# A change to a kernel

A Trainium2 kernel in raw Bass. Each change is traced through the code before it is run; then its result is given, and at the end why.

## The inputs

From the reference program:

~~~python
D_MODEL = 1024
BATCH = 1
SEQ = 512
DEPTH = 2
D_MIX = D_MODEL
A_WIDTH = D_MIX // 2
B_WIDTH = D_MIX - A_WIDTH
A_HEADS = 4
A_HEAD_DIM = A_WIDTH // A_HEADS
CHUNK = 128
B_HEADS = 4
B_VAL_DIM = B_WIDTH // B_HEADS
B_KEY_DIM = B_VAL_DIM // 2
QK_WIDTH = B_HEADS * B_KEY_DIM
GATE_RANK = 16
GATE_NORMALIZER = 16.0
N_IN = 2 * A_WIDTH + 2 * QK_WIDTH + 2 * B_WIDTH + 2 * GATE_RANK
D_FF = 2816
CONV_WIDTH = 3
EPS = 1e-6
kernel_name = "hybrid_gmlp_gla_convffn_encoder"
_drawn_inputs = setup_inputs
def setup_inputs(seed: int = 0) -> dict:
    key = jax.random.key(seed)
    ks = jax.random.split(key, 20)
    f32 = jnp.float32
    nrm = lambda k, shape, scale: jax.random.normal(k, shape, f32) * scale
    return {
        "x": nrm(ks[0], (BATCH, SEQ, D_MODEL), 1.0),
        "g_mix": 1.0 + nrm(ks[1], (DEPTH, D_MODEL), 0.02),
        "w_in": nrm(ks[2], (DEPTH, D_MODEL, N_IN), D_MODEL ** -0.5),
        "w_s": nrm(ks[3], (DEPTH, A_HEADS, CHUNK, CHUNK), CHUNK ** -0.5),
        "b_s": 1.0 + nrm(ks[4], (DEPTH, A_HEADS, CHUNK), 0.1),
        "ln_g": 1.0 + nrm(ks[5], (DEPTH, A_HEADS, A_HEAD_DIM), 0.02),
        "ln_b": nrm(ks[6], (DEPTH, A_HEADS, A_HEAD_DIM), 0.02),
        "w_gate_f": nrm(ks[7], (DEPTH, GATE_RANK, QK_WIDTH), GATE_RANK ** -0.5),
        "b_gate_f": nrm(ks[8], (DEPTH, QK_WIDTH), 0.1),
        "w_gate_b": nrm(ks[9], (DEPTH, GATE_RANK, QK_WIDTH), GATE_RANK ** -0.5),
        "b_gate_b": nrm(ks[10], (DEPTH, QK_WIDTH), 0.1),
        "g_gla": 1.0 + nrm(ks[11], (DEPTH, B_HEADS, B_VAL_DIM), 0.02),
        "w_out": nrm(ks[12], (DEPTH, D_MIX, D_MODEL), D_MIX ** -0.5),
        "g_ffn": 1.0 + nrm(ks[13], (DEPTH, D_MODEL), 0.02),
        "w_up": nrm(ks[14], (DEPTH, D_MODEL, 2 * D_FF), D_MODEL ** -0.5),
        "conv_w": nrm(ks[15], (DEPTH, CONV_WIDTH, 2 * D_FF), CONV_WIDTH ** -0.5),
        "conv_b": nrm(ks[16], (DEPTH, 2 * D_FF), 0.02),
        "w_down": nrm(ks[17], (DEPTH, D_FF, D_MODEL), D_FF ** -0.5),
        "g_final": 1.0 + nrm(ks[18], (D_MODEL,), 0.02),
    }
def setup_inputs(seed=0):
    import zlib
    import numpy as np
    out = dict(_drawn_inputs(seed))
    spreads = {}
    factors = {'ln_g': 4.7,
     'ln_b': 4.745,
     'b_gate_f': 3.6,
     'b_gate_b': 3.343,
     'g_gla': 5.315,
     'g_ffn': 2.988,
     'conv_b': 3.093,
     'g_final': 2.906}
    for name, (base, spread) in spreads.items():
        noise = np.random.default_rng([zlib.crc32(name.encode()), seed]).standard_normal(out[name].shape)
        drawn = base * np.exp(spread * noise) if base else spread * noise
        out[name] = __import__('jax').numpy.asarray(drawn.astype(out[name].dtype))
    for name, factor in factors.items():
        out[name] = (out[name] * factor).astype(out[name].dtype)
    return out
~~~

## The kernel

This version passes the check below. Parts that the changes do not touch are left out, as marked.

~~~python
from contextlib import ExitStack
import concourse.bass as bass
from concourse import mybir
F32 = mybir.dt.float32
F32R = mybir.dt.float32r
U32 = mybir.dt.uint32
ALU = mybir.AluOpType
AXIS = mybir.AxisListType
ACT = mybir.ActivationFunctionType
P = 128
D, S, DEPTH = 1024, 512, 2
KT = D // P
CH = S // P
HEADS, DK = 4, 64
RANK = 16
DFF = 2816
FT = DFF // P
FULL_PARTS = 2
LAST_TILES = FT - FULL_PARTS * KT
EPS = 1e-6
RING = 4
SLAB = KT * P
N_K, N_Q, N_VB, N_VA, N_U, N_G, N_OUT = 0, 2, 4, 8, 12, 16, 20
N_FFN = N_OUT + KT
PART = 3 * KT
N_LAST = N_FFN + FULL_PARTS * PART
NS = N_LAST + 2 * LAST_TILES + KT
assert NS % RING == 0 and N_FFN % RING == 0 and N_LAST % RING == 0 and LAST_TILES % 2 == 0
HALVES = (slice(0, S // 2), slice(S // 2, S))
H = S // 2
KP = KT // 2
QUADS = KT // RING
# ... lines 33 to 45 left out
def encoder(nc, xT, slabs, rank_w, gate_w, gate_b, spatial_w, spatial_b, ln_gb, gains, gla_gain, conv, consts, outT):
    with ExitStack() as ctx:
        def sb(name, shape, dt=F32):
            return ctx.enter_context(nc.sbuf_tensor(name, shape, dt))
        def sem(name):
            return ctx.enter_context(nc.semaphore(name))
# ... lines 52 to 54 left out
        feat_hi = sb("feat_hi", [P, 4 * S], F32R)
        feat_lo = sb("feat_lo", [P, 4 * S], F32R)
        with nc.sbuf_tensor("u", [P, 4 * S], F32) as u:
            pass
        feat2_hi = sb("feat2_hi", [P, 4 * S], F32R)
        with nc.sbuf_tensor("va", [P, 4 * S], F32) as va:
            pass
        feat2_lo = sb("feat2_lo", [P, 4 * S], F32R)
        w_raw = sb("w_raw", [P, RING * SLAB])
        w_hi = sb("w_hi", [P, RING * SLAB], F32R)
# ... lines 65 to 68 left out
        t_hi = sb("t_hi", [P, KP * 3 * H], F32R)
        t_lo = sb("t_lo", [P, KP * 3 * H], F32R)
        sb("arena_last", [P, 3 * S])
        sum_s2 = sb("sum_s2", [P, SLAB])
# ... lines 73 to 76 left out
        RW = KT * 2 * RANK
# ... lines 78 to 86 stand in the diff
        consts_sb = sb("consts_sb", [P, 2 * P])
# ... lines 88 to 101 left out
        ident, after = (consts_sb[:, i * P:(i + 1) * P] for i in range(2))
        def slot(i, n=1):
            return arena[:, i * S:(i + n) * S]
# ... lines 105 to 114 left out
        sq = [slot(12 + i) for i in range(8)]
        vb = [slot(16 + t) for t in range(4)]
# ... lines 117 to 123 stand in the diff
        y = [bank[:, :] for bank in side_banks]
        silu_of = [y[0], y[2]]
        gated = [y[1], y[3]]
# ... lines 127 to 140 left out
        def rank_of(L):
            raw = rank_raw[:, bass.ds(L * RW, RW)].rearrange("p (k r) -> p k r", k=KT)
# ... lines 143 to 146 left out
        raw_part = [[sem(f"raw_part{j}_{part}") for part in range(2)] for j in range(2)]
        hi_part = [sem(f"hi_part{j}") for j in range(2)]
        lo_part = [sem(f"lo_part{j}") for j in range(2)]
# ... lines 150 to 155 stand in the diff
        side_ready = sem("side_ready")
# ... lines 157 to 187 left out
        feat_hi_done, feat_ready = sem("feat_hi_done"), sem("feat_ready")
        x_done = sem("x_done")
        y_ready, centre_done, taps_done = sem("y_ready"), sem("centre_done"), sem("taps_done")
        silu_done, gated_done = sem("silu_done"), sem("gated_done")
# ... lines 192 to 198 stand in the diff
        waits_passed = sem("waits_passed")
        NF = KT + FT
        NX = 4 * KT
        NY = 2 * FT
        def on_its_own(eng):
# ... lines 204 to 211 stand in the diff
            eng.dma_start(x[:, first * S:(first + n) * S].rearrange("p (k s) -> p k s", k=n),
# ... lines 213 to 215 left out
        def _(sp):
            def load_slab(L, q, j):
                sp.wait_ge(lo_done, L * NS + q * RING + (j + 1))
                sp.dma_start(w_raw[:, j * SLAB:(j + 1) * SLAB],
                             slabs[bass.ds(L * NS + q * RING + j, 1), :, :].rearrange("o p n -> (o p) n")
                             ).then_inc(raw_loaded[j], 16)
# ... lines 222 to 238 left out
            with sp.Fori(0, DEPTH) as L:
# ... lines 240 to 242 left out
                with sp.If(L < 1):
# ... lines 244 to 246 left out
                    sp.dma_start(gate_b_sb[:, :], gate_b).then_inc(vec_loaded, 16)
                for dst, src in (
                        (gate_sb[:, :], gate_w[bass.ds(L, 1), :, :].rearrange("o p n -> (o p) n")),
                        (spatial_sb[:, :], spatial_w[bass.ds(L, 1), :, :].rearrange("o p n -> (o p) n")),
# ... lines 251 to 259 stand in the diff
                sp.dma_start(outT[first * P:(first + n) * P, w].rearrange("(k p) s -> p k s", p=P),
                             slot(12 + first, n).rearrange("p (k s) -> p k s", k=n)[:, :, w]
# ... lines 262 to 267 left out
        def _(pool):
# ... lines 269 to 284 left out
            def low_slabs(L, first, end):
                with pool.Fori(L * (NS // RING) + first // RING, L * (NS // RING) + end // RING) as q:
                    for j in range(RING):
                        pool.wait_ge(hi_done, q * RING + (j + 1))
                        low(j, raw(j)).then_inc(lo_done, 1)
# ... lines 290 to 318 stand in the diff
        def _(act):
            def split_hi(j):
                w = slice(j * SLAB, (j + 1) * SLAB)
                act.activation(w_hi[:, w], w_raw[:, w], ACT.Copy).then_inc(hi_done, 1)
# ... lines 323 to 325 left out
            def gain_hi(m, r):
                act.activation(xg_hi[:, bass.ds(m * S, S)], x[:, bass.ds(m * S, S)], ACT.Copy,
                               scale=gains_sb[:, bass.ds(r * KT + m, 1)]).then_inc(xg_hi_done, 1)
# ... lines 329 to 390 left out
            with act.Fori(0, DEPTH) as L:
# ... lines 392 to 528 left out
                def up_quad(slab, tile, feat):
                    for b in range(2):
                        f = L * FT + tile + b
                        for v in range(2):
# ... lines 533 to 536 left out
                            act.activation(z[j], y[j], ACT.Identity,
                                           scale=conv_sb[:, bass.ds(coef + 1, 1)],
                                           bias=conv_sb[:, bass.ds(coef + 3, 1)]).then_inc(centre_done, 1)
                            act.wait_ge(raw_loaded[j], 16 * (L * (NS // RING)) + 4 * slab + 32)
                            split_hi(j)
                            if v == 0:
                                act.wait_ge(taps_done, f * 4 + 2)
                                act.activation(silu_of[b], z[j], ACT.Silu).then_inc(silu_done, 1)
# ... lines 545 to 617 stand in the diff
                    with act.If(L * NS + (slab + m + RING) < DEPTH * NS):
                        act.wait_ge(raw_loaded[j], 16 * (L * (NS // RING)) + 4 * slab + 16 * (m // RING) + 32)
# ... lines 620 to 639 stand in the diff
                act.activation(ln_std[:, 0:1], ones[:, 0:1], ACT.Sqrt)
# ... lines 641 to 665 left out
        def _(dve):
# ... lines 667 to 706 left out
            with dve.Fori(0, DEPTH) as L:
# ... lines 708 to 883 left out
                def up_quad(slab, tile, feat, feat_lo_of):
# ... lines 885 to 888 left out
                    for b in range(2):
                        f = L * FT + tile + b
                        for v in range(2):
# ... lines 892 to 900 left out
                            for tap, to, of in ((0, z[j][:, 1:S], y[j][:, 0:S - 1]),
                                                (2, z[j][:, 0:S - 1], y[j][:, 1:S])):
                                dve.scalar_tensor_tensor(out=to, in0=of,
                                                         scalar=conv_sb[:, bass.ds(coef + tap, 1)], in1=to,
                                                         op0=ALU.mult, op1=ALU.add).then_inc(taps_done, 1)
                                dve.wait_ge(taps_done, f * 4 + (2 * v + tap // 2 + 1))
# ... lines 907 to 914 stand in the diff
                    def taps(b, v):
                        j = 2 * b + v
                        coef = ((f + b) * 2 + v) * 4
                        dve.wait_ge(centre_done, (f + b) * 2 + v + 1)
                        dve.wait_ge(y_ready, (f + b) * 2 + v + 1)
                        for tap, to, of in ((0, z[j][:, 1:S], y[j][:, 0:S - 1]),
                                            (2, z[j][:, 0:S - 1], y[j][:, 1:S])):
                            dve.scalar_tensor_tensor(out=to, in0=of,
                                                     scalar=conv_sb[:, bass.ds(coef + tap, 1)], in1=to,
                                                     op0=ALU.mult, op1=ALU.add).then_inc(taps_done, 1)
                            dve.wait_ge(taps_done, (f + b) * 4 + (2 * v + tap // 2 + 1))
# ... lines 926 to 945 stand in the diff
                    dve.tensor_tensor(t1, gated[0][:, H:S], even_copy, ALU.subtract).then_inc(t_done, 1)
                    taps(1, 0)
# ... lines 948 to 1032 stand in the diff
                def last_down(m):
                    add_to_x(L * NS + (m + N_LAST + 2 * LAST_TILES), m, m % RING)
# ... lines 1035 to 1090 left out
        def _(pe):
# ... lines 1092 to 1132 left out
            for L in range(DEPTH):
# ... lines 1134 to 1314 left out
                with pe.Fori(0, KT // RING) as q:
                    for j in (1, 2, 3):
# ... lines 1317 to 1319 left out
                        if j == 1:
                            project_pair(feat, KT, (feat_ready, L * NF))
                        else:
                            project(j, feat)
# ... lines 1324 to 1330 stand in the diff
                            pe.wait_ge(ssq_added, (L * 2 + 2) * KT)
# ... lines 1332 to 1346 left out
                def unit(bank, slot_of, pairs, moving, first):
                    for k in pairs:
                        for r in range(2):
                            a = slot_of * SLAB + r * (SLAB // 2) + k * P
                            xh, xl = moving(k)
                            out = acc[bank][:, r * H:(r + 1) * H]
                            pe.matmul(out, w_hi[:, a:a + P], xh, start=(first and k == 0 and r == 0), stop=False,
                                      skip_group_check=True)
                            pe.matmul(out, w_hi[:, a:a + P], xl, start=False, stop=False, skip_group_check=True)
                            last = pe.matmul(out, w_lo[:, a:a + P], xh, start=False, stop=(k == KP - 1),
                                             skip_group_check=True)
                    return last
# ... lines 1359 to 1368 left out
                b11, t1, b21, b22 = part_of(0, 0), part_of(0, 1), part_of(1, 0), part_of(1, 1)
# ... lines 1370 to 1426 stand in the diff
                    tiles = KT if part < FULL_PARTS else LAST_TILES
                    slab = N_FFN + part * PART
# ... lines 1429 to 1499 left out
    slabs = []
# ... lines 1501 to 1507 left out
        for first in range(0, FT, KT):
# ... lines 1509 to 1517 left out
    slabs = np.stack(slabs)
# ... lines 1519 to 1547 left out
~~~

## The check

Each version is built for the chip and then run in the instruction-level simulator with its race detector on. The run must end, and the outputs must be finite and agree with the reference within bounds. A version can fail by a data race, a semaphore race, a deadlock, NaN or inf, wrong values, a read of memory that it has not written, or a refusal by the build. The simulator fills memory that was never written with NaN and refuses most reads of bytes that still belong to an earlier tile.

## Change 1, to the kernel above

~~~diff
--- before.py
+++ after.py
@@ -78,9 +78,9 @@
         rank_split = sb("rank_split", [P, KT * P], F32R)
         gate_sb = sb("gate_sb", [P, 4 * P])
         gate_b_sb = sb("gate_b_sb", [P, DEPTH * 4])
-        spatial_sb = sb("spatial_sb", [P, HEADS * P])
-        spatial_b_sb = sb("spatial_b_sb", [P, HEADS * P])
-        ln_sb = sb("ln_sb", [P, 2 * HEADS * P])
+        mixer_sb = sb("mixer_sb", [P, 4 * HEADS * P])
+        spatial_sb, spatial_b_sb = mixer_sb[:, 0:HEADS * P], mixer_sb[:, HEADS * P:2 * HEADS * P]
+        ln_sb = mixer_sb[:, 2 * HEADS * P:4 * HEADS * P]
         gains_sb = sb("gains_sb", [P, (2 * DEPTH + 1) * KT])
         gla_sb = sb("gla_sb", [P, DEPTH * HEADS])
         conv_sb = sb("conv_sb", [P, DEPTH * FT * 8])
@@ -117,7 +117,8 @@
         mt = vb
         state = arena[:, 20 * S:23 * S].rearrange("p (s d r e) -> p s d r e", s=3, d=2, r=2)
         z = [slot(i) for i in range(4)]
-        sum_s1, sum_s4 = slot(4, 2), slot(6, 2)
+        sum_s4, sum_s1 = mixer_sb[:, 0:SLAB], mixer_sb[:, SLAB:2 * SLAB]
+        second_raw = {1: slot(4, 2), 3: slot(6, 2)}
         t_raw, even_copy = slot(20, 2), slot(22)[:, 0:H]
         acc = [ctx.enter_context(nc.psum_tensor(f"acc{i}", [P, S], F32)) for i in range(RING)]
         side_banks = [ctx.enter_context(nc.psum_tensor(f"side{i}", [P, S], F32)) for i in range(RING)]
@@ -150,6 +151,7 @@
         gains_loaded, par_loaded = sem("gains_loaded"), sem("par_loaded")
         rank_loaded, vec_loaded = sem("rank_loaded"), sem("vec_loaded")
         raw_loaded = [sem(f"raw_loaded{i}") for i in range(RING)]
+        second_loaded = {j: sem(f"second_loaded{j}") for j in (1, 3)}
         hi_done, lo_done = sem("hi_done"), sem("lo_done")
         group_used = sem("group_used")
         acc_ready = sem("acc_ready")
@@ -192,7 +194,8 @@
         final_done, out_stored = sem("final_done"), sem("out_stored")
         half_ready, x_half_done = sem("half_ready"), sem("x_half_done")
         sq_half_done, ssq_half_done = sem("sq_half_done"), sem("ssq_half_done")
-        hi_sum, lo_sum, sum_done = sem("hi_sum"), sem("lo_sum"), sem("sum_done")
+        hi_sum, lo_sum = sem("hi_sum"), sem("lo_sum")
+        sum_done, sum_done_pool = sem("sum_done"), sem("sum_done_pool")
         unit_done, unit_added = sem("unit_done"), sem("unit_added")
         even_copied, t2_done, t_done = sem("even_copied"), sem("t2_done"), sem("t_done")
         t_hi_done, t_ready = sem("t_hi_done"), sem("t_ready")
@@ -204,8 +207,10 @@
             eng.sem_inc(waits_passed, 1)
         def raw(j):
             return w_raw[:, j * SLAB:(j + 1) * SLAB]
-        def quad_at(L, part, g):
-            return L * (FULL_PARTS * QUADS) + part * QUADS + g, part * PART + (N_FFN + 2 * KT + g * RING)
+        def raw_of(g, j):
+            return second_raw[j] if g and j in second_raw else raw(j)
+        def quads_at(L, part):
+            return L * FULL_PARTS + part, part * PART + (N_FFN + 2 * KT)
         def load_x(eng, g):
             first, n = X_GROUPS[g][0], len(X_GROUPS[g])
             rows = xT[first * P:(first + n) * P, :].rearrange("(k p) s -> p k s", p=P)
@@ -251,9 +256,31 @@
                         (spatial_b_sb[:, :], spatial_b[bass.ds(L, 1), :].broadcast_to([P, HEADS * P])),
                         (ln_sb[:, :], ln_gb[bass.ds(L, 1), :].broadcast_to([P, 2 * HEADS * P]))):
                     sp.dma_start(dst, src).then_inc(par_loaded, 16)
-                with sp.Fori(1, NS // RING) as q:
+                def load_groups(first, end):
+                    with sp.Fori(first, end) as q:
+                        for j in range(RING):
+                            load_slab(L, q, j)
+                def load_second_quad(part):
+                    _, slab = quads_at(L, part)
+                    n = L * NS + slab + RING
+                    def load(j, done):
+                        sp.dma_start(raw_of(1, j), slabs[bass.ds(n + j, 1), :, :].rearrange("o p n -> (o p) n")
+                                     ).then_inc(done, 16)
+                    for j in second_raw:
+                        load(j, second_loaded[j])
                     for j in range(RING):
-                        load_slab(L, q, j)
+                        sp.wait_ge(lo_done, n + j + 1)
+                        if j in second_raw:
+                            sp.sem_inc(raw_loaded[j], 16)
+                        else:
+                            load(j, raw_loaded[j])
+                before = 1
+                for part in range(FULL_PARTS):
+                    second = (quads_at(0, part)[1] + RING) // RING
+                    load_groups(before, second)
+                    load_second_quad(part)
+                    before = second + 1
+                load_groups(before, NS // RING)
             def store(half, first, n):
                 w = HALVES[half]
                 sp.wait_ge(final_done, half * KT + first + n)
@@ -290,29 +317,51 @@
             def low(slot_of, source):
                 w = slice(slot_of * SLAB, (slot_of + 1) * SLAB)
                 return pool.tensor_tensor(w_lo[:, w], source, w_hi[:, w].bitcast(F32), ALU.subtract)
-            def low_quad(L, part, g):
-                n, slab = quad_at(L, part, g)
-                pool.wait_ge(hi_sum, 3 * n + 1)
+            def low_quads(L, part):
+                m, slab = quads_at(L, part)
+                n = L * NS + slab
+                pool.wait_ge(hi_sum, 6 * m + 1)
                 low(0, raw(0)).then_inc(lo_sum, 1)
-                pool.wait_ge(hi_sum, 3 * n + 2)
+                pool.wait_ge(raw_loaded[1], 16 * (n // RING) + 16)
+                pool.wait_ge(raw_loaded[3], 16 * (n // RING) + 16)
+                if m:
+                    pool.wait_ge(sum_done, 6 * m)
+                pool.tensor_tensor(sum_s1, raw(1), raw(3), ALU.add).then_inc(sum_done_pool, 1)
+                pool.wait_ge(sum_done_pool, 2 * m + 1)
+                pool.tensor_tensor(sum_s2[:, :], sum_s1, raw(0), ALU.subtract).then_inc(sum_done_pool, 1)
+                pool.wait_ge(hi_sum, 6 * m + 2)
                 low(1, sum_s1).then_inc(lo_sum, 1)
-                pool.wait_ge(hi_done, L * NS + slab + 1)
-                pool.wait_ge(sum_done, 4 * n + 4)
+                pool.wait_ge(hi_done, n + 1)
+                pool.wait_ge(sum_done, 6 * m + 2)
                 low(2, sum_s2[:, :]).then_inc(lo_done, 1)
-                pool.wait_ge(hi_sum, 3 * n + 3)
+                pool.wait_ge(hi_sum, 6 * m + 3)
                 low(3, raw(2)).then_inc(lo_sum, 1)
-                pool.wait_ge(hi_done, L * NS + slab + 2)
+                pool.wait_ge(hi_done, n + 2)
                 low(0, raw(1)).then_inc(lo_done, 1)
-                pool.wait_ge(hi_done, L * NS + slab + 3)
+                pool.wait_ge(hi_done, n + 3)
                 low(1, sum_s4).then_inc(lo_done, 1)
-                pool.wait_ge(hi_done, L * NS + slab + 4)
+                pool.wait_ge(hi_done, n + 4)
                 low(2, raw(3)).then_inc(lo_done, 1)
+                pool.wait_ge(hi_sum, 6 * m + 4)
+                low(3, raw(0)).then_inc(lo_sum, 1)
+                pool.wait_ge(hi_sum, 6 * m + 5)
+                low(1, sum_s1).then_inc(lo_sum, 1)
+                pool.wait_ge(hi_sum, 6 * m + 6)
+                low(0, raw(2)).then_inc(lo_sum, 1)
+                pool.wait_ge(hi_done, n + 5)
+                pool.wait_ge(sum_done, 6 * m + 6)
+                low(2, sum_s2[:, :]).then_inc(lo_done, 1)
+                pool.wait_ge(hi_done, n + 6)
+                low(3, second_raw[1]).then_inc(lo_done, 1)
+                pool.wait_ge(hi_done, n + 7)
+                low(1, sum_s4).then_inc(lo_done, 1)
+                pool.wait_ge(hi_done, n + 8)
+                low(2, second_raw[3]).then_inc(lo_done, 1)
             for L in range(DEPTH):
                 before = RING if L == 0 else 0
                 for part in range(FULL_PARTS):
                     low_slabs(L, before, N_FFN + part * PART + 2 * KT)
-                    for g in range(QUADS):
-                        low_quad(L, part, g)
+                    low_quads(L, part)
                     before = N_FFN + (part + 1) * PART
                 low_slabs(L, before, NS)
         @block.scalar
@@ -545,73 +594,106 @@
                         act.wait_ge(gated_done, f + 1)
                         on_its_own(act)
                         act.activation(feat(b), gated[b], ACT.Copy).then_inc(feat_hi_done, 1)
-                def up_pair(slab, tile, stage, even, odd, t_of, split):
+                def raw_at(j, slab):
+                    act.wait_ge(raw_loaded[j], 16 * (L * (NS // RING)) + 4 * slab + 16)
+                def unit_hi(slot_of, source, done):
+                    act.activation(w_hi[:, slot_of * SLAB:(slot_of + 1) * SLAB], source, ACT.Copy).then_inc(done, 1)
+                def up_pair(slab, tile, stage, even, odd, t_of, down=None):
                     f = L * FT + tile
-                    for b in range(2):
-                        for v in range(2):
-                            j = 2 * b + v
-                            coef = ((f + b) * 2 + v) * 4
-                            act.wait_ge(y_ready, (f + b) * 2 + v + 1)
-                            on_its_own(act)
-                            act.activation(z[j], y[j], ACT.Identity,
-                                           scale=conv_sb[:, bass.ds(coef + 1, 1)],
-                                           bias=conv_sb[:, bass.ds(coef + 3, 1)]).then_inc(centre_done, 1)
-                            split(j)
-                            if j == 2:
-                                act.wait_ge(t_done, stage * 2 + 1)
-                                on_its_own(act)
-                                act.activation(even(H), t_raw[:, 0:H], ACT.Copy).then_inc(t_hi_done, 1)
-                            if v == 0:
-                                act.wait_ge(taps_done, (f + b) * 4 + 2)
-                                act.activation(silu_of[b], z[j], ACT.Silu).then_inc(silu_done, 1)
-                        if b == 0:
-                            act.wait_ge(gated_done, f + 1)
-                            act.activation(even_copy, gated[0][:, 0:H], ACT.Copy).then_inc(even_copied, 1)
-                            act.activation(even(0), gated[0][:, 0:H], ACT.Copy).then_inc(feat_hi_done, 1)
+                    def centre(b, v):
+                        j = 2 * b + v
+                        coef = ((f + b) * 2 + v) * 4
+                        act.wait_ge(y_ready, (f + b) * 2 + v + 1)
+                        on_its_own(act)
+                        act.activation(z[j], y[j], ACT.Identity,
+                                       scale=conv_sb[:, bass.ds(coef + 1, 1)],
+                                       bias=conv_sb[:, bass.ds(coef + 3, 1)]).then_inc(centre_done, 1)
+                    def silu(b):
+                        act.wait_ge(taps_done, (f + b) * 4 + 2)
+                        act.activation(silu_of[b], z[2 * b], ACT.Silu).then_inc(silu_done, 1)
+                    def next_hi(j):
+                        raw_at(j, slab + RING)
+                        split_hi(j)
+                    if down is not None:
+                        m, first = down
+                    centre(0, 0)
+                    if down is None:
+                        next_hi(0)
+                    else:
+                        raw_at(0, first)
+                        unit_hi(0, raw(0), hi_sum)
+                    silu(0)
+                    centre(0, 1)
+                    if down is None:
+                        next_hi(1)
+                    else:
+                        act.wait_ge(sum_done_pool, 2 * m + 1)
+                        unit_hi(1, sum_s1, hi_sum)
+                    act.wait_ge(gated_done, f + 1)
+                    act.activation(even_copy, gated[0][:, 0:H], ACT.Copy).then_inc(even_copied, 1)
+                    act.activation(even(0), gated[0][:, 0:H], ACT.Copy).then_inc(feat_hi_done, 1)
+                    centre(1, 0)
+                    act.wait_ge(t_done, stage * 2 + 1)
+                    on_its_own(act)
+                    act.activation(even(H), t_raw[:, 0:H], ACT.Copy).then_inc(t_hi_done, 1)
+                    if down is None:
+                        next_hi(2)
+                    else:
+                        act.wait_ge(sum_done_pool, 2 * m + 2)
+                        unit_hi(2, sum_s2[:, :], hi_done)
+                    silu(1)
+                    if down is None:
+                        centre(1, 1)
+                        next_hi(3)
+                    else:
+                        act.wait_ge(acc_ready, L * NS + slab + RING)
+                        raw_at(2, first)
+                        unit_hi(3, raw(2), hi_sum)
+                        centre(1, 1)
+                        act.wait_ge(unit_done, 14 * m + 1)
+                        act.wait_ge(sum_done, 6 * m + 2)
+                        unit_hi(0, raw(1), hi_done)
                     act.wait_ge(t_done, stage * 2 + 2)
                     on_its_own(act)
                     act.activation(odd, gated[1], ACT.Copy).then_inc(feat_hi_done, 1)
                     act.activation(t_of, t_raw[:, H:4 * H], ACT.Copy).then_inc(t_hi_done, 1)
-                def raw_at(j, slab):
-                    act.wait_ge(raw_loaded[j], 16 * (L * (NS // RING)) + 4 * slab + 16)
-                def unit_hi(slot_of, source, done):
-                    act.activation(w_hi[:, slot_of * SLAB:(slot_of + 1) * SLAB], source, ACT.Copy).then_inc(done, 1)
-                def first_units(n, slab, j):
-                    if j == 0:
-                        raw_at(0, slab)
-                        unit_hi(0, raw(0), hi_sum)
-                    elif j == 1:
-                        act.wait_ge(sum_done, 4 * n + 1)
-                        unit_hi(1, sum_s1, hi_sum)
-                    elif j == 2:
-                        act.wait_ge(sum_done, 4 * n + 2)
-                        unit_hi(2, sum_s2[:, :], hi_done)
-                    else:
-                        raw_at(2, slab)
-                        unit_hi(3, raw(2), hi_sum)
-                def last_units(n, slab):
-                    act.wait_ge(unit_done, 7 * n + 1)
-                    act.wait_ge(sum_done, 4 * n + 4)
-                    unit_hi(0, raw(1), hi_done)
-                    act.wait_ge(unit_done, 7 * n + 2)
+                def down_quads(part):
+                    m, slab = quads_at(L, part)
+                    act.wait_ge(unit_done, 14 * m + 2)
                     unit_hi(1, sum_s4, hi_done)
-                    act.wait_ge(unit_done, 7 * n + 3)
+                    act.wait_ge(unit_done, 14 * m + 3)
                     unit_hi(2, raw(3), hi_done)
-                def down_quads(part):
-                    n, slab = quad_at(L, part, 0)
-                    last_units(n, slab)
-                    act.wait_ge(unit_done, 7 * n + 5)
-                    first_units(n + 1, slab + RING, 0)
-                    first_units(n + 1, slab + RING, 1)
-                    act.wait_ge(unit_done, 7 * n + 6)
-                    first_units(n + 1, slab + RING, 3)
-                    act.wait_ge(unit_done, 7 * n + 7)
-                    first_units(n + 1, slab + RING, 2)
-                    last_units(n + 1, slab + RING)
-                    for j in range(RING):
-                        act.wait_ge(unit_done, 7 * n + (12, 13, 14, 14)[j])
-                        raw_at(j, slab + 2 * RING)
-                        split_hi(j)
+                    act.wait_ge(unit_done, 14 * m + 4)
+                    raw_at(0, slab + RING)
+                    unit_hi(3, raw(0), hi_sum)
+                    act.wait_ge(unit_done, 14 * m + 5)
+                    act.wait_ge(sum_done, 6 * m + 3)
+                    unit_hi(1, sum_s1, hi_sum)
+                    act.wait_ge(unit_done, 14 * m + 6)
+                    raw_at(2, slab + RING)
+                    unit_hi(0, raw(2), hi_sum)
+                    act.wait_ge(unit_done, 14 * m + 7)
+                    act.wait_ge(sum_done, 6 * m + 5)
+                    unit_hi(2, sum_s2[:, :], hi_done)
+                    act.wait_ge(unit_done, 14 * m + 8)
+                    unit_hi(3, second_raw[1], hi_done)
+                    act.wait_ge(unit_done, 14 * m + 9)
+                    act.wait_ge(sum_done, 6 * m + 6)
+                    unit_hi(1, sum_s4, hi_done)
+                    act.wait_ge(unit_done, 14 * m + 10)
+                    act.wait_ge(second_loaded[3], 16 * m + 16)
+                    unit_hi(2, second_raw[3], hi_done)
+                    act.wait_ge(unit_done, 14 * m + 11)
+                    raw_at(0, slab + 2 * RING)
+                    split_hi(0)
+                    act.wait_ge(unit_done, 14 * m + 13)
+                    raw_at(1, slab + 2 * RING)
+                    split_hi(1)
+                    act.wait_ge(unit_done, 14 * m + 14)
+                    raw_at(2, slab + 2 * RING)
+                    split_hi(2)
+                    raw_at(3, slab + 2 * RING)
+                    split_hi(3)
                 def last_down(slab, m, next_first):
                     j = m % RING
                     act.wait_ge(acc_ready, L * NS + slab + (m + 1))
@@ -620,20 +702,16 @@
                         split_hi(j)
                     emit(m, j, L * 2 + 2, (x_done, L * NX + (m + NX - KT + 1 + RING)), not next_first)
                 with act.Fori(0, FULL_PARTS) as part:
-                    def stage_of(half, dst, q, split):
-                        up_pair(part * PART + q * RING + (N_FFN + half * 8), part * KT + q * 2 + half * 4,
-                                L * (FULL_PARTS * KP) + part * KP + q + half * 2,
-                                lambda at: dst[:, bass.ds(q * (2 * S) + at, H)], dst[:, bass.ds(q * (2 * S) + S, S)],
-                                t_hi[:, bass.ds((q + half * 2) * (3 * H), 3 * H)], split)
-                    def next_slab(half, q):
-                        def split(j):
-                            raw_at(j, part * PART + q * RING + (N_FFN + half * 8 + RING))
-                            split_hi(j)
-                        return split
-                    with act.Fori(0, 2) as q:
-                        stage_of(0, feat_hi, q, next_slab(0, q))
-                    stage_of(1, feat2_hi, 0, next_slab(1, 0))
-                    stage_of(1, feat2_hi, 1, lambda j: first_units(*quad_at(L, part, 0), j))
+                    def stage_of(k, down=None):
+                        hi, at = (feat_hi, feat2_hi)[k // 2], (k % 2) * 2 * S
+                        up_pair(part * PART + (N_FFN + k * RING), part * KT + 2 * k,
+                                L * (FULL_PARTS * KP) + part * KP + k,
+                                lambda a: hi[:, at + a:at + a + H], hi[:, at + S:at + 2 * S],
+                                t_hi[:, k * 3 * H:(k + 1) * 3 * H], down)
+                    stage_of(0)
+                    stage_of(1)
+                    stage_of(2)
+                    stage_of(3, quads_at(L, part))
                     down_quads(part)
                 for q in range(LAST_TILES // 2):
                     up_quad(N_LAST + q * RING, FULL_PARTS * KT + 2 * q, lambda b: featT(True, 2 * q + b))
@@ -907,8 +985,26 @@
                         dve.wait_ge(silu_done, f + 1)
                         dve.tensor_tensor(gated[b], silu_of[b], z[2 * b + 1], ALU.mult).then_inc(gated_done, 1)
                     low_part(1)
-                def up_pair(slab, tile, stage, hi, lo, t_at, sums, added):
-                    f = L * FT + tile
+                def pair_parts(k):
+                    hi, lo = (feat_hi, feat2_hi)[k // 2], (feat_lo, feat2_lo)[k // 2]
+                    at = (k % 2) * 2 * S
+                    return (lambda a, n: hi[:, at + a:at + a + n]), (lambda a, n: lo[:, at + a:at + a + n])
+                def odd_low(part, k):
+                    hi, lo = pair_parts(k)
+                    t_at = slice(k * 3 * H, (k + 1) * 3 * H)
+                    stage = L * (FULL_PARTS * KP) + part * KP + k
+                    dve.wait_ge(feat_hi_done, L * NF + part * KT + (KT + 2 * k + 2))
+                    dve.tensor_tensor(lo(S, S), gated[1], hi(S, S).bitcast(F32), ALU.subtract).then_inc(feat_ready, 1)
+                    dve.wait_ge(t_hi_done, stage * 2 + 2)
+                    dve.tensor_tensor(t_lo[:, t_at], t_raw[:, H:4 * H], t_hi[:, t_at].bitcast(F32),
+                                      ALU.subtract).then_inc(t_ready, 1)
+                def up_pair(part, k):
+                    f = L * FT + part * KT + 2 * k
+                    slab = part * PART + (N_FFN + k * RING)
+                    stage = L * (FULL_PARTS * KP) + part * KP + k
+                    hi, lo = pair_parts(k)
+                    t1, t2, t3, t4 = (t_raw[:, i * H:(i + 1) * H] for i in range(4))
+                    m, first = quads_at(L, part)
                     def scale(j):
                         dve.wait_ge(acc_ready, L * NS + slab + (j + 1))
                         dve.tensor_tensor(y[j], acc[j][:, :], rstdT[:, :], ALU.mult).then_inc(y_ready, 1)
@@ -926,20 +1022,19 @@
                     def gate(b):
                         dve.wait_ge(silu_done, f + b + 1)
                         dve.tensor_tensor(gated[b], silu_of[b], z[2 * b + 1], ALU.mult).then_inc(gated_done, 1)
-                    t1, t2, t3, t4 = (t_raw[:, i * H:(i + 1) * H] for i in range(4))
                     scale(0)
+                    if k:
+                        odd_low(part, k - 1)
                     taps(0, 0)
-                    if sums is not None:
-                        sums(1)
-                        sums(2)
                     scale(1)
                     taps(0, 1)
                     gate(0)
-                    if sums is not None:
-                        sums(4)
-                        sums(3)
+                    if k == KP - 1:
+                        dve.wait_ge(sum_done_pool, 2 * m + 2)
+                        dve.wait_ge(raw_loaded[2], 16 * (L * (NS // RING)) + 4 * first + 16)
+                        dve.tensor_tensor(sum_s4, raw(2), sum_s2[:, :], ALU.subtract).then_inc(sum_done, 1)
                     scale(2)
-                    dve.wait_ge(feat_hi_done, L * NF + tile + (KT + 1))
+                    dve.wait_ge(feat_hi_done, L * NF + part * KT + (KT + 2 * k + 1))
                     dve.tensor_tensor(lo(0, H), gated[0][:, 0:H], hi(0, H).bitcast(F32),
                                       ALU.subtract).then_inc(feat_ready, 1)
                     dve.wait_ge(even_copied, stage + 1)
@@ -948,85 +1043,64 @@
                     dve.wait_ge(t_hi_done, stage * 2 + 1)
                     dve.tensor_tensor(lo(H, H), t1, hi(H, H).bitcast(F32), ALU.subtract).then_inc(t_ready, 1)
                     scale(3)
+                    if k == KP - 1:
+                        dve.tensor_tensor(raw(1), raw(0), raw(1), ALU.subtract).then_inc(sum_done, 1)
                     taps(1, 1)
                     gate(1)
                     dve.wait_ge(gated_done, f + 2)
                     dve.tensor_tensor(t2, gated[1][:, H:S], t1, ALU.subtract).then_inc(t2_done, 1)
                     dve.wait_ge(t2_done, stage + 1)
-                    dve.tensor_tensor(t3, t2, gated[0][:, 0:H], ALU.subtract)
-                    dve.tensor_tensor(t4, gated[1][:, 0:H], t2, ALU.subtract).then_inc(t_done, 1)
-                    if added is not None:
-                        added()
-                    dve.wait_ge(feat_hi_done, L * NF + tile + (KT + 2))
-                    dve.tensor_tensor(lo(S, S), gated[1], hi(S, S).bitcast(F32), ALU.subtract).then_inc(feat_ready, 1)
-                    dve.wait_ge(t_hi_done, stage * 2 + 2)
-                    dve.tensor_tensor(t_lo[:, t_at], t_raw[:, H:4 * H], t_hi[:, t_at].bitcast(F32),
-                                      ALU.subtract).then_inc(t_ready, 1)
-                def sums_of(part, g):
-                    n, slab = quad_at(L, part, g)
-                    def loaded(j):
-                        dve.wait_ge(raw_loaded[j], 16 * (L * (NS // RING)) + 4 * slab + 16)
-                    def make(which):
-                        if which == 1:
-                            loaded(1)
-                            loaded(3)
-                            if g:
-                                dve.wait_ge(lo_sum, 3 * n - 1)
-                            dve.tensor_tensor(sum_s1, raw(1), raw(3), ALU.add).then_inc(sum_done, 1)
-                        elif which == 2:
-                            loaded(0)
-                            dve.wait_ge(sum_done, 4 * n + 1)
-                            if g:
-                                dve.wait_ge(lo_done, L * NS + slab + 1)
-                            dve.tensor_tensor(sum_s2[:, :], sum_s1, raw(0), ALU.subtract).then_inc(sum_done, 1)
-                        elif which == 4:
-                            loaded(2)
-                            dve.wait_ge(sum_done, 4 * n + 2)
-                            if g:
-                                dve.wait_ge(lo_done, L * NS + slab + 3)
-                            dve.tensor_tensor(sum_s4, raw(2), sum_s2[:, :], ALU.subtract).then_inc(sum_done, 1)
-                        else:
-                            dve.tensor_tensor(raw(1), raw(0), raw(1), ALU.subtract).then_inc(sum_done, 1)
-                    return make
+                    dve.tensor_tensor(t4, gated[1][:, 0:H], t2, ALU.subtract)
+                    dve.tensor_tensor(t3, t2, gated[0][:, 0:H], ALU.subtract).then_inc(t_done, 1)
                 def add_unit(g, i, half, bank, n_units, done, before=None):
                     if before is not None:
                         dve.wait_ge(unit_added, before)
                     dve.wait_ge(unit_done, n_units)
-                    to = x[:, g * RING * S:(g + 1) * RING * S].rearrange("p (r i s) -> p r i s", r=2, i=2)
-                    to = to[:, :, i, half * H:(half + 1) * H]
-                    dve.tensor_tensor(to, to, acc[bank][:, :].rearrange("p (r s) -> p r s", r=2),
-                                      ALU.add).then_inc(done, 1)
+                    to = x[:, g * RING * S:(g + 1) * RING * S].rearrange("p (r i t s) -> p r i t s", r=2, i=2, t=2)
+                    of = acc[bank][:, :].rearrange("p (r s) -> p r s", r=2)
+                    if half is None:
+                        to, of = to[:, :, i, :, :], of.unsqueeze(2).broadcast_to([P, 2, 2, H])
+                    else:
+                        to = to[:, :, i, half, :]
+                    dve.tensor_tensor(to, to, of, ALU.add).then_inc(done, 1)
+                def down_quads(part):
+                    m, slab = quads_at(L, part)
+                    n = L * NS + slab
+                    units, added = 14 * m, 6 * m
+                    loads = 16 * (L * (NS // RING)) + 4 * slab + 32
+                    add_unit(0, 0, 0, 0, units + 1, unit_added)
+                    odd_low(part, KP - 1)
+                    add_unit(0, 1, 1, 1, units + 2, unit_added)
+                    dve.wait_ge(second_loaded[1], 16 * m + 16)
+                    dve.wait_ge(second_loaded[3], 16 * m + 16)
+                    dve.wait_ge(lo_sum, 6 * m + 2)
+                    dve.tensor_tensor(sum_s1, second_raw[1], second_raw[3], ALU.add).then_inc(sum_done, 1)
+                    add_unit(0, 0, 1, 0, units + 3, unit_added)
+                    dve.wait_ge(raw_loaded[0], loads)
+                    dve.tensor_tensor(second_raw[1], raw(0), second_raw[1], ALU.subtract).then_inc(sum_done, 1)
+                    add_unit(0, 0, 0, 2, units + 4, x_done, added + 1)
+                    dve.wait_ge(sum_done, 6 * m + 3)
+                    dve.wait_ge(lo_done, n + 1 + RING)
+                    dve.tensor_tensor(sum_s2[:, :], sum_s1, raw(0), ALU.subtract).then_inc(sum_done, 1)
+                    add_unit(0, 0, 1, 1, units + 5, x_done, added + 3)
+                    dve.wait_ge(raw_loaded[2], loads)
+                    dve.wait_ge(sum_done, 6 * m + 5)
+                    dve.wait_ge(lo_done, n + 3 + RING)
+                    dve.tensor_tensor(sum_s4, raw(2), sum_s2[:, :], ALU.subtract).then_inc(sum_done, 1)
+                    add_unit(0, 1, None, 0, units + 6, x_done, added + 2)
+                    dve.wait_ge(x_done, L * NX + part * KT + (KT + RING + 3))
+                    add_unit(0, 1, 0, 2, units + 7, x_done)
+                    add_unit(1, 0, 0, 3, units + 8, unit_added)
+                    add_unit(1, 1, 1, 1, units + 9, unit_added)
+                    add_unit(1, 0, 1, 3, units + 10, unit_added)
+                    add_unit(1, 0, 0, 2, units + 11, x_done, added + 4)
+                    add_unit(1, 1, 1, 3, units + 12, x_done, added + 5)
+                    add_unit(1, 0, 1, 1, units + 13, x_done, added + 6)
+                    add_unit(1, 1, 0, 3, units + 14, x_done)
                 with dve.Fori(0, FULL_PARTS) as part:
-                    def stage_of(half, hi, lo, q, sums=None, added=None):
-                        up_pair(part * PART + q * RING + (N_FFN + half * 8), part * KT + q * 2 + half * 4,
-                                L * (FULL_PARTS * KP) + part * KP + q + half * 2,
-                                lambda at, n: hi[:, bass.ds(q * (2 * S) + at, n)],
-                                lambda at, n: lo[:, bass.ds(q * (2 * S) + at, n)],
-                                bass.ds((q + half * 2) * (3 * H), 3 * H), sums, added)
-                    n, _ = quad_at(L, part, 0)
-                    with dve.Fori(0, 2) as q:
-                        stage_of(0, feat_hi, feat_lo, q)
-                    stage_of(1, feat2_hi, feat2_lo, 0)
-                    stage_of(1, feat2_hi, feat2_lo, 1, sums_of(part, 0),
-                             lambda: add_unit(0, 0, 0, 0, 7 * n + 1, unit_added))
-                    add_unit(0, 1, 1, 1, 7 * n + 2, unit_added)
-                    add_unit(0, 0, 1, 0, 7 * n + 3, unit_added)
-                    add_unit(0, 0, 1, 1, 7 * n + 4, x_done, 3 * n + 3)
-                    add_unit(0, 1, 1, 0, 7 * n + 5, x_done, 3 * n + 2)
-                    make = sums_of(part, 1)
-                    make(1)
-                    add_unit(0, 0, 0, 2, 7 * n + 6, x_done, 3 * n + 1)
-                    make(2)
-                    make(4)
-                    make(3)
-                    add_unit(0, 1, 0, 0, 7 * n + 7, x_done)
-                    add_unit(1, 0, 0, 3, 7 * n + 8, unit_added)
-                    add_unit(1, 1, 1, 2, 7 * n + 9, unit_added)
-                    add_unit(1, 0, 1, 3, 7 * n + 10, unit_added)
-                    add_unit(1, 0, 0, 1, 7 * n + 11, x_done, 3 * n + 4)
-                    add_unit(1, 1, 1, 3, 7 * n + 12, x_done, 3 * n + 5)
-                    add_unit(1, 0, 1, 2, 7 * n + 13, x_done, 3 * n + 6)
-                    add_unit(1, 1, 0, 3, 7 * n + 14, x_done)
+                    for k in range(KP):
+                        up_pair(part, k)
+                    down_quads(part)
                 for q in range(LAST_TILES // 2):
                     up_quad(N_LAST + q * RING, FULL_PARTS * KT + 2 * q, lambda b: featT(True, 2 * q + b),
                             lambda b: featT(False, 2 * q + b))
@@ -1324,7 +1398,7 @@
                 def up_first(slab, x_before, with_scale):
                     for j in range(RING):
                         slab_wait(slab + j)
-                        pe.wait_ge(x_done, L * NX + (x_before + RING + j + 1 + RING))
+                        pe.wait_ge(x_done, L * NX + (x_before + RING + (j + 1 if with_scale or j != 1 else 3) + RING))
                         project(j, xg, ready=(xg_ready, L * 16 + KT) if with_scale and j == 0 else None)
                         if with_scale and j == 0:
                             pe.wait_ge(o_gated, L * 4 + 2)
@@ -1370,57 +1444,58 @@
                 t2, t3, t4 = t_part(2), t_part(3), t_part(4)
                 every_pair = range(KP)
                 def down_quads(part):
-                    n, slab = quad_at(L, part, 0)
+                    m, slab = quads_at(L, part)
+                    n = L * NS + slab + RING
                     feats = L * NF + KT + part * KT
-                    stages = 2 * KP * (L * FULL_PARTS + part)
+                    stages = 2 * KP * m
                     ys = L * NY + part * 2 * KT + 2 * KT - RING
                     xs = L * NX + RING + KT + part * KT
-                    pe.wait_ge(lo_sum, 3 * n + 1)
+                    pe.wait_ge(lo_sum, 6 * m + 1)
                     pe.wait_ge(y_ready, ys + 1)
                     pe.wait_ge(feat_ready, feats + KT - 1)
                     unit(0, 0, every_pair, b11, True).then_inc(unit_done, 1)
-                    pe.wait_ge(lo_sum, 3 * n + 2)
+                    pe.wait_ge(lo_sum, 6 * m + 2)
                     pe.wait_ge(y_ready, ys + 2)
                     pe.wait_ge(t_ready, stages + 2 * KP - 1)
                     unit(1, 1, every_pair, t1, True).then_inc(unit_done, 1)
-                    pe.wait_ge(lo_sum, 3 * n + 3)
+                    pe.wait_ge(lo_sum, 6 * m + 3)
                     pe.wait_ge(y_ready, ys + 3)
                     unit(2, 3, range(0, 2), b21, True)
-                    pe.wait_ge(lo_done, L * NS + slab + 1 + RING)
-                    pe.wait_ge(unit_added, 3 * n + 1)
+                    pe.wait_ge(lo_done, n + 1)
+                    pe.wait_ge(unit_added, 6 * m + 1)
                     unit(0, 2, range(0, 3), t2, False)
                     pe.wait_ge(t_ready, stages + 2 * KP)
                     unit(0, 2, range(3, 4), t2, False).then_inc(unit_done, 1)
-                    pe.wait_ge(lo_done, L * NS + slab + 3 + RING)
-                    pe.wait_ge(unit_added, 3 * n + 2)
                     pe.wait_ge(feat_ready, feats + KT)
+                    unit(2, 3, range(2, 4), b21, False).then_inc(unit_done, 1)
+                    pe.wait_ge(lo_done, n + 3)
+                    pe.wait_ge(unit_added, 6 * m + 2)
                     unit(1, 1, every_pair, b22, False).then_inc(unit_done, 1)
-                    pe.wait_ge(unit_added, 3 * n + 3)
+                    pe.wait_ge(unit_added, 6 * m + 3)
                     unit(0, 0, every_pair, t3, False).then_inc(unit_done, 1)
-                    unit(2, 3, range(2, 4), b21, False).then_inc(unit_done, 1)
-                    pe.wait_ge(lo_done, L * NS + slab + 4 + RING)
+                    pe.wait_ge(lo_done, n + 4)
+                    pe.wait_ge(x_done, xs + 1)
+                    unit(2, 2, every_pair, t4, True).then_inc(unit_done, 1)
+                    pe.sem_inc(acc_ready, RING)
+                    pe.wait_ge(lo_sum, 6 * m + 4)
+                    pe.wait_ge(y_ready, ys + 4)
+                    unit(3, 3, every_pair, b11, True).then_inc(unit_done, 1)
+                    pe.wait_ge(lo_sum, 6 * m + 5)
                     pe.wait_ge(x_done, xs + 2)
-                    unit(0, 2, every_pair, t4, False).then_inc(unit_done, 1)
-                    pe.sem_inc(acc_ready, RING)
-                    n, slab, xs = n + 1, slab + RING, xs + RING
-                    pe.wait_ge(lo_sum, 3 * n + 1)
-                    pe.wait_ge(y_ready, ys + 4)
-                    unit(3, 0, every_pair, b11, True).then_inc(unit_done, 1)
-                    pe.wait_ge(lo_sum, 3 * n + 2)
-                    pe.wait_ge(x_done, xs - RING + 3)
-                    unit(2, 1, every_pair, t1, True).then_inc(unit_done, 1)
-                    pe.wait_ge(lo_done, L * NS + slab + 1 + RING)
-                    pe.wait_ge(unit_added, 3 * n + 1)
+                    unit(1, 1, every_pair, t1, True).then_inc(unit_done, 1)
+                    pe.wait_ge(lo_done, n + 5)
+                    pe.wait_ge(unit_added, 6 * m + 4)
                     unit(3, 2, every_pair, t2, False).then_inc(unit_done, 1)
-                    pe.wait_ge(lo_sum, 3 * n + 3)
-                    unit(1, 3, every_pair, b21, True).then_inc(unit_done, 1)
-                    pe.wait_ge(lo_done, L * NS + slab + 2 + RING)
-                    pe.wait_ge(unit_added, 3 * n + 3)
-                    unit(3, 0, every_pair, t3, False).then_inc(unit_done, 1)
-                    pe.wait_ge(lo_done, L * NS + slab + 3 + RING)
-                    unit(2, 1, every_pair, b22, False).then_inc(unit_done, 1)
-                    pe.wait_ge(lo_done, L * NS + slab + 4 + RING)
-                    pe.wait_ge(x_done, xs + 2)
+                    pe.wait_ge(lo_sum, 6 * m + 6)
+                    pe.wait_ge(x_done, xs + 4)
+                    unit(2, 0, every_pair, b21, True).then_inc(unit_done, 1)
+                    pe.wait_ge(lo_done, n + 6)
+                    pe.wait_ge(unit_added, 6 * m + 6)
+                    unit(3, 3, every_pair, t3, False).then_inc(unit_done, 1)
+                    pe.wait_ge(lo_done, n + 7)
+                    unit(1, 1, every_pair, b22, False).then_inc(unit_done, 1)
+                    pe.wait_ge(lo_done, n + 8)
+                    pe.wait_ge(x_done, xs + 6)
                     unit(3, 2, every_pair, t4, False).then_inc(unit_done, 1)
                     pe.sem_inc(acc_ready, RING)
                 for part in range(FULL_PARTS + 1):
~~~

### Trace

1. The hunks, in order.
- `mixer_sb` (4·512 = 2048 columns) replaces `spatial_sb`, `spatial_b_sb` and `ln_sb`.
- `sum_s4` and `sum_s1` move to `mixer_sb[:, 0:1024]` and `[1024:2048]`. `second_raw` takes arena slots 4-5 and 6-7.
- `second_loaded` and `sum_done_pool` are new semaphores. `quads_at` gives one index m per part.
- SP: the load loop is cut around each part's second down quad.
- Pool: `low_quads` also makes the first `sum_s1` and `sum_s2`.
- Act: `up_pair` is unrolled and `down_quads` reordered.
- DVE: `odd_low` is deferred, `add_unit` may broadcast over halves, `down_quads` is new.
- PE: one `up_first` wait changes; units change order, banks and slots.

2. Space and shape. 512+512+1024 columns become 2048, so SBUF does not grow. SLAB = 1024 = 2·S, so `slot(4, 2)` holds a slab. In `add_unit`, 4·S = 2048 = 2·2·2·256. The `None` form has output [P,2,2,256] and input [P,2,1,256] broadcast to it, with one PSUM input and one SBUF input, which is legal on the Vector engine.

3. SP indices. NS = 96, N_FFN = 28, PART = 24. Part 0 has quads at slabs 44 and 48, part 1 at 68 and 72. `second` is 12, then 18, so the calls cover 1..11, 12, 13..17, 18, 19..23: every group once. Counts on `raw_loaded[1]` and `[3]` stay whole through `sp.sem_inc(raw_loaded[j], 16)`. Could that increment overlap a pending wait? The quad-one waiter on those two is Pool, which passes before its `lo_done` n+2 and n+4, on which SP waits. Closed.

4. The second loads carry no wait of their own. Can they hit live bytes in slots 4-7? The preceding wait, for slab 47, needs the low half of slab 43. Its high half is made in stage 2 of the same part, after `y_ready` there, so the layer's mixer work lies behind it by the engine chain. For part 1, part 0's readers (`low(3, second_raw[1])`, `low(2, second_raw[3])`, the Act copies, and DVE's `sum_s1` and `second_raw[1]` sums) precede `lo_done` values already waited on. The names of other tenants of slots 4-7 are left out; the old sums occupied the same slots in nearly the same span.

5. Is `mixer_sb` overwritten while parameters are needed, or reloaded while sums are live? Pool's first `sum_s1` write follows `hi_sum` 6m+1, from FFN stage 3. SP reaches layer 1's parameter loads only after waiting on `lo_done` of the tail groups, beyond slab 75. Pool's lows of both sums are earlier. Both directions are ordered.

6. Refill of raw slots. `raw(0)` reloads after n+1, which Pool signals after `hi_sum` 6m+1, its own `sum_s2`, and `sum_done` 6m+2 (the DVE `raw(1)` subtraction). `raw(2)` reloads after n+3, past `sum_s4` and `low(3, raw(2))`. For the third group, `raw(0)` waits for the next quad's first `lo_done`, behind `sum_done` 6m+6. Each reader is covered.

7. Sum counters for m = 0. DVE: `sum_s4` 1, `raw(1)` 2, `sum_s1` 3, `second_raw[1]` 4, `sum_s2` 5, `sum_s4` 6. Rewriting `sum_s1` waits `lo_sum` 2; `sum_s2` waits `lo_done` n+5 in DVE's n, the first low of `sum_s2`; `sum_s4` waits n+7, the low of the old `sum_s4`. At m = 1 Pool waits `sum_done` 6, past DVE's last reads. At m = 3 the value is 18, same pattern. DVE reads of its own sums wait 3 and 5, as the Trainium skill's warning about same-engine read-after-write asks.

8. Does Act read `second_raw[1]` before it is replaced? It waited `sum_done` 6m+5, and the replacement is 6m+4. `second_raw[3]` has `second_loaded[3]`; Pool inherits that through `hi_done` n+8.

9. Deferred `odd_low(part, k-1)`. It reads `gated[1]` = y[3] and `t_raw` after `scale(0)`, which writes only y[0]. `scale(3)` and the new `t1` come later, and `t_hi_done` covers Act's read of `t_raw`. Side banks: Act reads y[0] in `centre(0, 0)` while DVE reads y[3]; banks differ. Later Act is on y[2] while DVE forms `t1` from y[1], and `silu(1)` writes y[2] while `scale(3)` writes y[3]. The PSUM collision rule in the Trainium skill is not met. Swapping t3 and t4 is harmless, both depending on t2.

10. Can stage 3 lock up? Act waits `unit_done` 14m+1 before the odd copy. PE's first unit needs `feat_ready` feats+7: three odd lows by `scale(0)` of stage 3 plus four even lows, all earlier. Unit 2 needs `t_ready` 7, likewise available. Unit 3's last pair needs the eighth, from `odd_low(part, 3)`, after DVE's first add of unit 1 and after Act's odd copy. No cycle. DVE's wait on `sum_done_pool` 2 needs only `hi_sum` 1 and loaded raws.

11. Units and banks, quad one: 1→bank 0, 2→bank 1, 3→bank 0, 4→bank 2, 5→bank 1, 6→bank 0, 7→bank 2. Overwrites wait `unit_added` 1, 2, 3 and `x_done` xs+1, matching the adds that read those banks. Sums: (0,0) = u1+u4; (0,1) half 1 = t1 + bank 0 after t3; half 0 = bank 0 after t3 + t4. The old code accumulated t4 into bank 0, giving the same total. The broadcast add waits `added + 2`, and the final half-0 add waits the third `x_done`.

12. Quad two: units 8, 10, 12, 14 on bank 3, 9 and 13 on bank 1, 11 on bank 2. Bank 1 waits xs+2 and bank 2 waits xs+4; bank 3 waits `unit_added` 4, 6 and `x_done` xs+6, the add of unit 12. Weight slots: 3 after 4, 1 after 5, 0 after 6, 2 after 7, then 3 after 8, 1 after 9, 2 after 10; next slabs after 11, 13, 14, 14. Each frees after its last unit.

13. `up_first`: bank 1 is last read by the third `x_done` of quad two, and the changed wait asks 3. Bank 2 asks 3 but is free at 1, bank 3 asks 4, bank 0 is free earlier. Totals for a part's down quads remain 8 `x_done`, 6 `unit_added`, 14 `unit_done`, 8 `acc_ready`.

14. Forecast. No open suspicion remains. The riskiest new access is the unguarded DMA into `second_raw`, closed by the preceding `sp.wait_ge(lo_done, ...)` in `load_slab`. The remainder rests on unseen slot tenants and builder limits. The version should pass.

Verdict before the run: it passes the check (chance of passing: 83 in 100).

### Result

The version passed the check. It also gave the right result on a Trainium2 chip.

## Why change 1 passed

A near version failed with a semaphore race:

~~~text
SemaphoreRace: Pool (I-396) waits for semaphore $119 raw_loaded1 >= 192, which can be met by SP (I-159) (incremented it to 192) and also by SP (I-186) (incremented it to 208): on hardware the wait may pass after either.
~~~

From that version to this one:

~~~diff
--- before.py
+++ after.py
@@ -152,4 +152,5 @@
         rank_loaded, vec_loaded = sem("rank_loaded"), sem("vec_loaded")
         raw_loaded = [sem(f"raw_loaded{i}") for i in range(RING)]
+        second_loaded = {j: sem(f"second_loaded{j}") for j in (1, 3)}
         hi_done, lo_done = sem("hi_done"), sem("lo_done")
         group_used = sem("group_used")
@@ -263,9 +264,15 @@
                     _, slab = quads_at(L, part)
                     n = L * NS + slab + RING
-                    for j in (1, 3, 0, 2):
-                        if j not in second_raw:
-                            sp.wait_ge(lo_done, n + j + 1)
+                    def load(j, done):
                         sp.dma_start(raw_of(1, j), slabs[bass.ds(n + j, 1), :, :].rearrange("o p n -> (o p) n")
-                                     ).then_inc(raw_loaded[j], 16)
+                                     ).then_inc(done, 16)
+                    for j in second_raw:
+                        load(j, second_loaded[j])
+                    for j in range(RING):
+                        sp.wait_ge(lo_done, n + j + 1)
+                        if j in second_raw:
+                            sp.sem_inc(raw_loaded[j], 16)
+                        else:
+                            load(j, raw_loaded[j])
                 before = 1
                 for part in range(FULL_PARTS):
@@ -675,5 +682,5 @@
                     unit_hi(1, sum_s4, hi_done)
                     act.wait_ge(unit_done, 14 * m + 10)
-                    raw_at(3, slab + RING)
+                    act.wait_ge(second_loaded[3], 16 * m + 16)
                     unit_hi(2, second_raw[3], hi_done)
                     act.wait_ge(unit_done, 14 * m + 11)
@@ -1065,6 +1072,6 @@
                     odd_low(part, KP - 1)
                     add_unit(0, 1, 1, 1, units + 2, unit_added)
-                    dve.wait_ge(raw_loaded[1], loads)
-                    dve.wait_ge(raw_loaded[3], loads)
+                    dve.wait_ge(second_loaded[1], 16 * m + 16)
+                    dve.wait_ge(second_loaded[3], 16 * m + 16)
                     dve.wait_ge(lo_sum, 6 * m + 2)
                     dve.tensor_tensor(sum_s1, second_raw[1], second_raw[3], ALU.add).then_inc(sum_done, 1)
~~~

The easiest place to break is the count on `raw_loaded[1]` and `raw_loaded[3]`. The second quad's slabs for these two go to `second_raw`, and their DMAs start early, with no wait of their own. In the near version those DMAs raised `raw_loaded[j]` directly. For the first quad at slab 44, Pool waits for `16 * (n // RING) + 16`, which is 16·11 + 16 = 192. One SP instruction raised `raw_loaded1` to 192 and another raised it to 208, with nothing making the second follow Pool's wait or the first increment. The message names this pair, and its rule decides: a wait must not be one that a later, unordered increment can also meet.

Here the early DMAs raise `second_loaded[j]`. The step to 208 is `sp.sem_inc(raw_loaded[j], 16)`, placed after `sp.wait_ge(lo_done, n + j + 1)`. With SP's n = 48 and j = 1 that asks for 50, which Pool signals with `low(0, raw(1)).then_inc(lo_done, 1)`, later in its own program than the wait for 192. For j = 3 it asks for 52, also later. The readers of the early data wait on `second_loaded`: DVE for both slabs, Act for slab 3; Pool inherits Act's wait through `hi_done`. The next part's early DMAs come only after further `lo_done` waits, so 16 and 32 do not mix.

The trace in hindsight. The forecast was right. Step 3 decided it: it asked whether the SP increment could overlap a pending wait, and closed that with Pool's place before the two `lo_done` values. Step 10 is false in "needs only hi_sum 1 and loaded raws": for m of 1 or more, Pool also passes `pool.wait_ge(sum_done, 6 * m)`, and it must finish `low_slabs` first. Those waits are met by earlier work, so no cycle arises. Step 11's "(0,0) = u1+u4" covers half 0 only; half 1 takes bank 0 after unit 3 plus bank 1 after unit 5, which the step leaves out. Step 14 put the riskiest access at the memory write into `second_raw`, while the near run shows the semaphore count as the sharper risk; step 3 had covered it. Steps 4 and 5 leaned on left-out users of arena slots 4 to 7 and of the mixer parameters. The pass settles those for the simulator, and the chip run gave the right result.

To carry over. When a DMA is moved ahead of the wait that used to hold it, check whether its semaphore still has a pending wait for a lower value; give the early transfer its own semaphore, or raise the shared one only after a signal that follows that wait or the increments it counts.
